# A change to a kernel

A Trainium2 kernel in Tile. Each change is traced through the code before it is run; then its result is given, and at the end why.

## The inputs

From the reference program:

~~~python
D_MODEL = 1024
BATCH = 1
SEQ = 1024
DEPTH = 1
CHUNK = 64
D_MIX = D_MODEL
HEAD_DIM = 64
SGU_WIDTH = D_MIX // 4
SGU_HEADS = SGU_WIDTH // HEAD_DIM
SGU_BLOCK = 128
S5_WIDTH = D_MIX // 4
S5_GROUP = 16
S5_N_GROUPS = S5_WIDTH // S5_GROUP
S5_STATE = 64
S5_DT_MIN = 0.001
S5_DT_MAX = 0.1
ATTN_WIDTH = D_MIX // 2
ATTN_HEADS = ATTN_WIDTH // HEAD_DIM
BAND_CHUNKS = 9
BAND = BAND_CHUNKS * CHUNK
MAX_REL = 256
IN_COLS = 2 * SGU_WIDTH + S5_WIDTH + 3 * ATTN_WIDTH
OUT_NORM_GROUP = 64
N_EXPERT_GROUPS = 4
EXPERTS_PER_GROUP = 4
N_EXPERTS = N_EXPERT_GROUPS * EXPERTS_PER_GROUP
TOP_K = 2
D_EXPERT = D_MODEL // 4
EPS = 1e-6
NEG_INF = -1e30
kernel_name = "hybrid_chunk_causal_parallel_heads_hmoe"
~~~

The reference program's inputs, by name, type and shape:

~~~text
x: float32 [1, 1024, 1024]
norm_mix: float32 [1, 1024]
w_in: float32 [1, 1024, 2304]
sgu_norm: float32 [1, 256]
sgu_w: float32 [1, 4, 128, 128]
sgu_b: float32 [1, 4, 128]
s5_lambda_re: float32 [1, 16, 64]
s5_lambda_im: float32 [1, 16, 64]
s5_log_dt: float32 [1, 16]
s5_b_re: float32 [1, 16, 64, 16]
s5_b_im: float32 [1, 16, 64, 16]
s5_c_re: float32 [1, 16, 16, 64]
s5_c_im: float32 [1, 16, 16, 64]
s5_d: float32 [1, 256]
s5_glu_w: float32 [1, 256, 256]
s5_glu_b: float32 [1, 256]
q_norm: float32 [1, 64]
k_norm: float32 [1, 64]
rel_bias: float32 [1, 8, 513]
out_norm: float32 [1, 1024]
w_out: float32 [1, 1024, 1024]
norm_ffn: float32 [1, 1024]
router_group_w: float32 [1, 1024, 4]
router_group_b: float32 [1, 4]
router_expert_w: float32 [1, 4, 1024, 4]
router_expert_b: float32 [1, 4, 4]
w_gate: float32 [1, 16, 1024, 256]
w_up: float32 [1, 16, 1024, 256]
w_down: float32 [1, 16, 256, 1024]
~~~

## The kernel

This version passes the check below. Parts that the changes do not touch are left out, as marked.

~~~python
import concourse.bass as bass
import concourse.tile as tile
from concourse import mybir
F32 = mybir.dt.float32
F32R = mybir.dt.float32r
BF = mybir.dt.bfloat16
I32 = mybir.dt.int32
AF = mybir.ActivationFunctionType
OP = mybir.AluOpType
AX = mybir.AxisListType
PSUM = bass.MemoryType.PSUM
DRAM = bass.MemoryType.DRAM
S = 1024
D = 1024
KD = 8
NT = 8
NH = 8
NG = 16
NE = 16
EPS = 1e-6
BIG = 1e30
MAGIC_I = 1597463007.0
RND = 12582912.0
SLOTS = 16
FARS = 9
FAR = {"xt", "s5c", "bc_in", "bcm", "s5d", "z5_0", "z5_1", "wsr", "wsh", "vn", "vh", "vl", "oa", "sqa", "w1t", "w1",
       "cs", "cst", "zz", "f5", "w2", "tp5", "yT", "sg5", "sq5", "gluw", "oc", "x2", "h2", "hg", "y", "rwd", "nrel", "zer", "vt"}
def trunk(tc, A, dbg=None, upto="all"):
    nc = tc.nc
    pe, dve, act, pool, sp = nc.tensor, nc.vector, nc.scalar, nc.gpsimd, nc.sync
    stack = []
    def enter(cm):
        stack.append(cm)
        return cm.__enter__()
    consts = enter(tc.tile_pool(name="consts", bufs=1))
    slots = enter(tc.tile_pool(name="slots", bufs=1))
    raws = enter(tc.tile_pool(name="raws", bufs=4))
    small = enter(tc.tile_pool(name="small", bufs=4))
    work = enter(tc.tile_pool(name="work", bufs=2))
    dram = enter(tc.tile_pool(name="dram", bufs=1, space=DRAM))
    region = [None]
    def phase(name):
        if region[0]:
            region[0].__exit__(None, None, None)
            stack.remove(region[0])
        region[0] = tc.tile_pool(name=name, bufs=1, reuse_waits="tile")
        pl = enter(region[0])
        def get(nm, shape, dt=F32, tag="a", bufs=16):
            return pl.tile(shape, dt, name=nm, tag=tag, bufs=bufs)
        return get
    local = phase("proj")
    psum_cm = tc.tile_pool(name="psum", bufs=1, space=PSUM)
    psum = enter(psum_cm)
    def const(name, shape, dt=F32):
        return consts.tile(shape, dt, name=name)
    def slot(name, shape, dt=F32, far=None):
        far = name in FAR if far is None else far
        return slots.tile(shape, dt, name=name, tag="far" if far else "slot", bufs=FARS if far else SLOTS)
    def raw(name, shape, dt=F32):
        return raws.tile(shape, dt, name=name, tag="raw")
    def big(name, shape, dt=F32):
        return psum.tile(shape, dt, name=name, tag="big", bufs=3)
    def acc(name, shape, dt=F32):
        return psum.tile(shape, dt, name=name, tag="acc", bufs=2)
    def bc(ap, shape):
        return ap.to_broadcast(shape)
    def dump(name, view):
        if dbg is not None and name in dbg:
            sp.dma_start(dbg[name], view)
    side = []
    def tick(n=1):
        while n and side:
            try:
                next(side[0])
                n -= 1
            except StopIteration:
                side.pop(0)
    def f32(ap):
        return ap.bitcast(F32)
    def rsqrt_steps(out, ss, n, mean):
        p = out.shape[0]
        h = small.tile([128, 16], F32, name="rq_h", tag="rq_h")
        a = small.tile([128, 16], F32, name="rq_a", tag="rq_a")
        y = small.tile([128, 16], F32, name="rq_y", tag="rq_y")
# ... lines 85 to 96 left out
    def rsqrt(*args):
        for _ in rsqrt_steps(*args):
            pass
    def split(hi, lo, src, eng_lo=None):
        act.activation(hi, src, AF.Copy)
        (eng_lo or dve).tensor_tensor(lo, src, f32(hi), op=OP.subtract)
    def mm3(out, ah, al, bh, bl, first, last):
        pe.matmul(out, ah, bh, start=first, stop=False)
        pe.matmul(out, ah, bl, start=False, stop=False)
        pe.matmul(out, al, bh, start=False, stop=last)
    x = A["x"].rearrange("b s d -> (b s) d")
    xt = {}
    def load_x(tb):
        t = slot("xt", [128, D])
        sp.dma_start(t, x[tb * 128:(tb + 1) * 128, :])
        return t
# ... lines 113 to 116 left out
    def junk():
        return work.tile([128, D], BF, name="junk", tag="w2")
    def bcast_row(name, src, n):
        t = slot(name, [128, n])
        act.dma_start(t, bass.AP(tensor=src.tensor, offset=src.offset, ap=[[0, 128], [1, n]]))
        return t
    gains = const("gains", [128, 3, KD])
    act.dma_start(gains, A["gT"])
    gmix, gout, gffn_ = (gains[:, i] for i in range(3))
    hT = [local(f"hTh{k}", [128, S], F32R) for k in range(KD)]
    lT = [local(f"hTl{k}", [128, S], F32R) for k in range(KD)]
    w_in = A["w_in"]
    def load_w(c0, n, far=()):
        his, los = [], []
        per = 1024 // n
        for r in range(KD // per):
            rw = raw("rw", [128, per, n])
            sp.dma_start(rw, w_in[r * per * 128:(r + 1) * per * 128, c0:c0 + n]
                         .rearrange("(k p) c -> p k c", p=128))
# ... lines 136 to 141 left out
    def proj(out, sel, w, ks=range(KD)):
        his, los = w
        for k in ks:
            mm3(out, hT[k][:, sel], lT[k][:, sel], his[k], los[k], k == ks[0], k == ks[-1])
    gz = []
    rs = const("rs", [128, NT])
    def sgu_proj(tb):
        a = acc("pj", [128, 512])
        proj(a, slice(tb * 128, (tb + 1) * 128), W["sgu"])
        if tb % 2 == 0:
            gz.append(slot("gz", [128, 2, 512]))
        act.activation(gz[tb // 2][:, tb % 2], a, AF.Gelu_apprx_tanh, scale=rs[:, tb:tb + 1])
    W = {}
    xs = {0: load_x(0), 1: load_x(1)}
    for pr in range(4):
# ... lines 157 to 172 left out
        ss = small.tile([128, 2], F32, name="ssx")
# ... lines 174 to 184 left out
    rsx = work.tile([128, NT, 16], F32, name="rsx", tag="w2")
# ... lines 186 to 201 left out
    def sgu():
        for tq in range(2):
            gq_ = gz[2 * tq:2 * tq + 2]
            sv = small.tile([128, 4], F32, name="sv")
            rv = small.tile([128, 4], F32, name="rv")
# ... lines 207 to 235 left out
            so = small.tile([128, 16], F32, name="so")
            ro = small.tile([128, 16], F32, name="ro")
# ... lines 238 to 291 left out
    SC = 6.283185
    def angles(eng, cs, mul, g0, ng, n, t1, t2):
        sh = [128, ng, n]
        m = bc(mul[:, None, :], sh)
        eng.tensor_tensor(t1, bc(f32(tH)[:, g0:g0 + ng, None], sh), m, op=OP.mult)
        eng.tensor_scalar(t2, t1, RND, RND, op0=OP.add, op1=OP.subtract)
        eng.tensor_tensor(t1, t1, t2, op=OP.subtract)
        eng.tensor_tensor(t2, bc(tL[:, g0:g0 + ng, None], sh), m, op=OP.mult)
        eng.tensor_tensor(t1, t1, t2, op=OP.add)
        eng.tensor_scalar(t2, t1, RND, RND, op0=OP.add, op1=OP.subtract)
        eng.tensor_tensor(cs[:, 1], t1, t2, op=OP.subtract)
        eng.tensor_scalar(t1, cs[:, 1], 0.25, None, op0=OP.add)
        eng.tensor_scalar(t2, t1, RND, RND, op0=OP.add, op1=OP.subtract)
        eng.tensor_tensor(cs[:, 0], t1, t2, op=OP.subtract)
        act.activation(cs, cs, AF.Sin, scale=SC)
    ak = const("ak", [128, 2, NG, 9])
# ... lines 308 to 349 left out
    bx, by = bc_in[:, 0], bc_in[:, 1]
# ... lines 351 to 365 left out
    lagd = dram.tile([NG, 16, 15 * 16], F32, name="lagd")
# ... lines 367 to 386 left out
    def s5():
# ... lines 388 to 395 left out
        def powers(b):
            g0 = 4 * b
            t = t_[b] = slot("w1t", [128, 2, 4, 8, 16])
            dve.tensor_tensor(t[:, 0], bc(akr[:, g0:g0 + 4, 0:8, None], sh), bc(P1[:, g0:g0 + 4, None, :], sh), op=OP.mult)
            pool.tensor_tensor(t[:, 1], bc(aki[:, g0:g0 + 4, 0:8, None], sh), bc(P2[:, g0:g0 + 4, None, :], sh), op=OP.mult)
            dve.tensor_tensor(t[:, 0], t[:, 0], t[:, 1], op=OP.add)
        def taps(b):
# ... lines 403 to 416 left out
            tp_[b] = work.tile([128, 4, 128], F32, name="tp5", tag="ohs")
# ... lines 418 to 449 left out
        def outputs(b):
            g0 = 4 * b
            w2 = w2_[b] = slot("w2", [128, 2, 4, 8, 16])
            ar, ai = bc(akr[:, g0:g0 + 4, 1:9, None], sh), bc(aki[:, g0:g0 + 4, 1:9, None], sh)
            p3, p4 = bc(P3[:, g0:g0 + 4, None, :], sh), bc(P4[:, g0:g0 + 4, None, :], sh)
            dve.tensor_tensor(w2[:, 0], ar, p3, op=OP.mult)
            pool.tensor_tensor(w2[:, 1], ai, p4, op=OP.mult)
            dve.tensor_tensor(w2[:, 0], w2[:, 0], w2[:, 1], op=OP.add)
            dve.tensor_copy(w2[0:64, 1], w2[64:128, 0])
            dve.tensor_scalar(w2[64:128, 1], w2[0:64, 0], -1.0, None, op0=OP.mult)
        def result(b):
            g0, w2, f, tp = 4 * b, w2_[b], f_[b], tp_[b]
            py = big("s5y", [128, 4, 8, 16])
            for g in range(4):
                o = py[:, g].rearrange("p i h -> p (i h)")
                for q in range(2):
                    pe.matmul(o, f[:, q, g, :], w2[:, q, g].rearrange("p i h -> p (i h)"), start=(q == 0), stop=False)
                pe.matmul(o, u5[b // 2][:, (g0 + g) % 8, :], tp[:, g, :], start=False, stop=True)
            yo = y5[b // 2][:, :, (b % 2) * 64:(b % 2) * 64 + 64].rearrange("p i (g h) -> p g i h", g=4)
            act.activation(yo, py, AF.Gelu_apprx_tanh)
# ... lines 470 to 513 left out
        for h in range(2):
# ... lines 515 to 517 left out
            s5s = small.tile([128, 8, 2], F32, name="s5s")
            r5s = small.tile([128, 8, 2], F32, name="r5s")
# ... lines 520 to 524 left out
    def qk_proj(name, w):
        out = []
        for tb in range(NT):
            a = acc("pj", [128, 512])
            proj(a, slice(tb * 128, (tb + 1) * 128), w)
            if tb % 2 == 0:
                out.append(slot(name, [128, 2, 512]))
                s16 = small.tile([128, 2, 8], F32, name="s16")
                r16 = small.tile([128, 2, 8], F32, name="r16")
            act.activation(out[-1][:, tb % 2], a, AF.Copy, scale=rs[:, tb:tb + 1])
            sq = work.tile([128, 512], F32, name="sqk", tag="w2")
# ... lines 536 to 552 left out
    def here(name, shape, i):
        return local(name, shape, F32R, tag="x", bufs=6) if i else raws.tile(shape, F32R, name=name, tag="raw")
# ... lines 555 to 586 left out
    for q in range(2):
        t = work.tile([128, 4, 128], F32, name="nb0", tag="ohs")
# ... lines 589 to 593 left out
    def scores(i, hs):
# ... lines 595 to 598 left out
        ps = big("ps", [128, 1024])
        st = local("st", [128, 640], tag="st", bufs=4) if i else st0[:, hs[0] // 4]
        mn = small.tile([128, 4], F32, name="mn")
        at = [off] if len(hs) == 1 else [512 * (h % 2) + n * (q // 2) for q, h in enumerate(hs)]
        for q, h in enumerate(hs):
            rows = slice(64 * (h % 2), 64 * (h % 2) + 64)
            for kp in range(j0 // 2, i // 2 + 1):
                c0, c1 = max(kp * 256, j0 * 128), min(kp * 256 + 256, (i + 1) * 128)
                o = ps[:, at[q] + c0 - off - base:at[q] + c1 - off - base]
                ks = slice(c0 - kp * 256, c1 - kp * 256)
                pe.matmul(o, q2s[i][:, h], kh[h // 4, kp][:, h % 4, ks], start=True, stop=False)
                pe.matmul(o, q2s[i][rows, h], kl[kp][rows, h // 2, ks], start=False, stop=True)
        for q, h in enumerate(hs):
            bias = nbias[h][:, 640 - n:] if i else nb0[h // 4][:, h % 4]
# ... lines 613 to 615 left out
    def soft(i, hs, ps, st, mn):
        n = (min(i, 4) + 1) * 128
        for q, h in enumerate(hs):
            v = st[:, q * n:q * n + n]
            act.activation(v, v, AF.Exp, scale=-1.0, bias=mn[:, q:q + 1], accum_out=ols[i][:, h:h + 1])
    ols, pos = {}, {}
    def swap(i, hs, ps, st, mn):
# ... lines 623 to 626 left out
        if i:
            ph = local("pth", [128, 5, 128], F32R, tag="pth", bufs=2)
            pl = local("ptl", [128, 5, 128], F32R, tag="ptl", bufs=2)
        elif hs[0]:
            pt = slot("pt0", [128, 2, 4, 128], F32R, far=True)
            ph, pl = pt[:, 0], pt[:, 1]
        else:
            ph, pl = (work.tile([128, 4, 128], F32R, name=n_, tag="w2") for n_ in ("pth", "ptl"))
        split(ph[:, :nb], pl[:, :nb], pp[:, :nb])
        return i, hs, ph, pl
    def weighted(i, hs, ph, pl):
# ... lines 638 to 646 left out
        if hs[-1] % 4 == 3:
            oT = work.tile([64, 4, 128], F32, name="ocT", tag="w2")
            act.activation(oT, po, AF.Copy)
            return i, hs[-1] // 4, oT
    def finish(i, hh, oT):
        p2 = acc("po2", [128, 4, 64])
        for q in range(4):
            pe.transpose(p2[:, q], oT[:, q], ident[0:64, 0:64])
        rl = small.tile([128, 4], F32, name="rl")
        dve.reciprocal(rl, ols[i][:, 4 * hh:4 * hh + 4])
        dve.tensor_tensor(oc[i // 2][:, i % 2, hh * 256:hh * 256 + 256].rearrange("p (h c) -> p h c", c=64), p2,
                          bc(rl[:, :, None], [128, 4, 64]), op=OP.mult)
    oTb, woh, wol, rwo, oT = [], [], [], [], {}
    gffn = br = wr = wr2 = None
    def ssm_T(h, q):
        p = acc("oTbp", [128, 4, 128])
        for i in range(4):
            pe.transpose(p[:, i], y5[h][:, 4 * q + i], ident)
        if q == 0:
            oTb.append((slot(f"oTbh{h}", [128, S], F32R), slot(f"oTbl{h}", [128, S], F32R, far=True)))
        oh, ol = (t.rearrange("p (c i) -> p i c", i=8)[:, 4 * q:4 * q + 4] for t in oTb[h])
        split(oh, ol, p)
    def o_norm(p_):
        s16 = small.tile([128, 2, 8], F32, name="s16")
        r16 = small.tile([128, 2, 8], F32, name="r16")
        for t in range(2):
            sq = work.tile([128, 512], F32, name="sqc", tag="w2")
# ... lines 674 to 678 left out
        for t in range(2):
            ov = oc[p_][:, t].rearrange("p (h c) -> p h c", c=64)
            pool.tensor_tensor(ov, ov, bc(r16[:, t, :, None], [128, 8, 64]), op=OP.mult)
    def o_T(tb, ks, get, psum_):
        if ks.start == 0:
            oT[tb] = [get(n_, [128, 6, 128], F32R) for n_ in ("oTh", "oTl")]
        p = psum_("oTp", [128, ks.stop - ks.start, 128])
        for k in range(ks.start, ks.stop):
            src = oa[tb // 4][:, tb % 4, k * 128:(k + 1) * 128] if k < 2 else \
                oc[tb // 2][:, tb % 2, (k - 2) * 128:(k - 1) * 128]
            pe.transpose(p[:, k - ks.start], src, ident)
        split(oT[tb][0][:, ks], oT[tb][1][:, ks], p)
    def w_out_load(k):
        rwo.append(raw("rwo", [128, D]))
        sp.dma_start(rwo[k], A["w_out"][k * 128:(k + 1) * 128, :])
    def w_out_split(k, get, eng=None):
        if k >= len(rwo):
            w_out_load(k)
        h = get("woh", [128, D], F32R)
        l = get("wol", [128, D], F32R)
        act.activation(h, rwo[k], AF.Copy, scale=gout[:, k:k + 1])
        (eng or dve).scalar_tensor_tensor(l, rwo[k], gout[:, k:k + 1], f32(h), op0=OP.mult, op1=OP.subtract)
        woh.append(h)
        wol.append(l)
    def out_steps(h):
# ... lines 704 to 713 left out
        if h == 7:
            gffn = bcast_row("gffn", A["norm_ffn"], D)
            wr = work.tile([128, KD, 20], F32, name="wr", tag="ohs")
# ... lines 717 to 719 left out
    def v_split(p_, ts):
        sh = [128, 2, 512]
        if ts.start == 0:
            vs[p_] = slot("v_h", sh, F32R), local("v_l", sh, F32R, tag="x", bufs=6) if p_ == 3 else \
                slot("v_l", sh, F32R, far=p_ == 2)
        h, l = vs[p_]
        if p_ or ts.start:
            pool.tensor_copy(h[:, ts], vt[p_][:, ts])
            pool.tensor_tensor(l[:, ts], vt[p_][:, ts], f32(h[:, ts]), op=OP.subtract)
        else:
            split(h[:, ts], l[:, ts], vt[p_][:, ts])
    plan = [(i, tuple(range(h, h + g))) for i in range(NT) for g in ({0: 4, 1: 2}.get(i, 1),) for h in range(0, NH, g)]
    prep, sc, sw, fin, last = None, {}, {}, None, len(plan)
    one = const("one", [128, 1])
    st0 = None
    for tb in range(NT):
        if tb in (1, 2, 3):
            for _ in (k_T, q_T, k_T)[tb - 1](int(tb == 3)) or ():
                pass
        if tb in (4, 5):
            n = tb - 4
            if n == 0:
                st0 = slot("st0", [128, 2, 512])
                ols[0] = small.tile([128, 8], F32, name="ol")
# ... lines 744 to 758 left out
    tick(100)
    local = phase("attn")
    for h in range(NH):
        nbias.append(local("nbias", [128, 640], tag="nb", bufs=8))
    for c0, c1 in ((384, 640), (0, 384)):
        for h, t in enumerate(nbias):
# ... lines 765 to 772 left out
    with tc.manual_schedule(engines=four):
        for n in range(2, last + 3):
            i, hs = plan[n] if n < last else (NT, (n - last,))
            h = hs[0]
            if 2 <= n - 2 < last:
                sw[n - 2] = swap(*sc[n - 2])
            if 2 <= n - 1 < last:
                soft(*sc[n - 1])
            if n < last:
                if h == 0:
                    ols[i] = small.tile([128, 8], F32, name="ol")
                sc[n] = (i, hs) + scores(i, hs)
            if fin:
                finish(*fin)
                fin = None
            if n != 4:
                fin = weighted(*sw[n - 2 if n < 4 else n - 3])
            if 0 < i < NT - 1 and h in (0, 4):
                prep = (k_T if h else q_T)(i + 1)
            if prep:
                next(prep, None)
            if (i, h) in ((1, 4), (2, 6), (6, 0)):
                v_split({1: 1, 2: 2, 6: 3}[i], slice(0, 2))
            if n == 3:
                v_split(0, slice(1, 2))
            if i in (2, 4, 6) and h == 0:
                oc.append(slot("oc", [128, 2, 512]))
            if (i, h) in ((1, 2), (1, 4), (2, 5), (2, 6)):
                ssm_T(i // 2, int((i, h) in ((1, 4), (2, 6))))
            if i in (2, 4, 6) and h == 4:
                side.append(o_norm(i // 2 - 1))
            tick(2 if i >= NT - 1 else 1)
            if i == 7:
                out_steps(h)
        finish(*fin)
        tick(100)
    if dbg is not None and "o_c" in dbg:
        for q in range(4):
            sp.dma_start(dbg["o_c"].rearrange("(t p) c -> p t c", p=128)[:, 2 * q:2 * q + 2], oc[q])
    local = phase("out")
    out = A["out"]
    h2d = dram.tile([S, D], F32, name="h2d")
    lg = const("lg", [128, NT, 20])
    def room(name, shape, dt=F32):
        return slot(name, shape, dt, far=True)
    wgu, wd = A["w_gu"], A["w_down"]
    class Expert:
        def __init__(self, e):
            self.e = e
            self.g = {}
            self.d = {}
        def fetch_gu(self, i, get, q=sp):
            t = get("rwg", [128, D])
            q.dma_start(t.rearrange("p (k c) -> p k c", k=2),
                        wgu[self.e].rearrange("(p k) c -> p k c", k=8)[:, 2 * i:2 * i + 2, :])
            self.g[i] = [t]
        def fetch_gu4(self, get, q=sp):
            for i in range(4):
                self.fetch_gu(i, get, q)
        def fetch_d2(self, q=sp):
            for r in range(2):
                t = raw("rwd", [128, D])
                q.dma_start(t, wd[self.e, r * 128:(r + 1) * 128, :])
                self.d[r] = [t]
        def hi(self, which, i, get=slot):
            pc = getattr(self, which)[i]
            pc.append(get(which + "h", [128, D], F32R))
            act.activation(pc[1], pc[0], AF.Copy)
        def lo(self, which, i, eng, get=None):
            pc = getattr(self, which)[i]
            t = (get or (local if which == "g" else room))(which + "l", [128, D], F32R)
            eng.tensor_tensor(t, pc[0], f32(pc[1]), op=OP.subtract)
            pc[0] = t
        def gu(self, k, r):
            l, h = self.g[k // 2]
            return [t[:, (k % 2) * 512:(k % 2) * 512 + 512].rearrange("p (m c) -> p m c", m=2)
                    [:, :, r * 128:(r + 1) * 128] for t in (h, l)]
        def dn(self, r, ns):
            l, h = self.d[r]
            return h[:, ns], l[:, ns]
    order = [4 * (i % 4) + i // 4 for i in range(NE)]
    X = [Expert(e) for e in order]
    xrs, x2s, x2p, x2T, r1s, lgp, accs = {}, {}, {}, {}, {}, {}, {}
    def o_load(tb):
        xrs[tb] = slot("xr", [128, D])
        sp.dma_start(xrs[tb], x[tb * 128:(tb + 1) * 128, :])
    def o_mm(tb, nb, ks):
        oh, ol_ = oT[tb]
        tsl = slice(tb * 128, (tb + 1) * 128)
        ns = slice(nb * 512, nb * 512 + 512)
        for k in ks:
            if k == 0:
                accs[nb] = acc("pj", [128, 512])
            if k in (2, 3):
                ah, al = oTb[k - 2][0][:, tsl], oTb[k - 2][1][:, tsl]
            else:
                kk = k if k < 2 else k - 2
                ah, al = oh[:, kk], ol_[:, kk]
            mm3(accs[nb], ah, al, woh[k][:, ns], wol[k][:, ns], k == 0, k == KD - 1)
            if k == KD - 1:
                if nb == 0:
                    x2s[tb] = slot("x2", [128, D], far=False)
                dve.tensor_tensor(x2s[tb][:, ns], accs[nb], xrs[tb][:, ns], op=OP.add)
    def x2_T(tb, q):
        if q == 0:
            x2p[tb] = big("x2p", [128, KD, 128])
            x2T[tb] = [slot(n_, [128, KD, 128], F32R) for n_ in ("x2Th", "x2Tl")]
            r1s[tb] = small.tile([128, 6], F32, name="r1")
        ks = slice(4 * q, 4 * q + 4)
        for k in range(4 * q, 4 * q + 4):
            pe.transpose(x2p[tb][:, k], x2s[tb][:, k * 128:(k + 1) * 128], ident)
        act.activation(junk()[:, 0:512], x2s[tb][:, q * 512:q * 512 + 512], AF.Square, accum_out=r1s[tb][:, q:q + 1])
        split(x2T[tb][0][:, ks], x2T[tb][1][:, ks], x2p[tb][:, ks])
        if q == 0:
            dve.tensor_scalar(r1s[tb][:, 0:1], r1s[tb][:, 0:1], D * EPS, None, op0=OP.add)
    def x2_norm(tb, between=None):
        e0, s1, h, hk, a, y = (r1s[tb][:, i:i + 1] for i in range(6))
        dve.tensor_scalar(h, s1, e0, 1.0 / D, op0=OP.add, op1=OP.mult)
        dve.tensor_scalar(y.bitcast(I32), h.bitcast(I32), -0.5, MAGIC_I, op0=OP.mult, op1=OP.add)
        dve.tensor_scalar(hk, h, -1.0 / 8192, None, op0=OP.mult)
        for hh, c in ((h, -3.0), (h, -12.0), (hk, 0.09375)):
            if c > 0 and between:
                between()
            dve.scalar_tensor_tensor(a, y, hh, y, op0=OP.mult, op1=OP.mult)
            dve.scalar_tensor_tensor(y, a, c, y, op0=OP.add, op1=OP.mult)
        r1s[tb] = y
    def logits(tb):
        a = lgp[tb] = big("lgp", [128, 512])
        for k, low in [(k, 0) for k in range(KD - 1)] + [(k, 1) for k in range(KD)] + [(KD - 1, 0)]:
            n = 20 if low else 40
            pe.matmul(a[0:n, 0:128], wr2[:, k, 0:n], x2T[tb][low][:, k], start=(k == 0 and not low),
                      stop=(k == KD - 1 and not low))
    def logits_T(tb):
        a = lgp[tb]
        ls = small.tile([40, 128], F32, name="ls", bufs=2)
        dve.tensor_copy(ls, a[0:40, 0:128])
        pe.transpose(a[:, 256:296], ls, ident[0:40, 0:40])
    def logits_add(tb):
        a = lgp[tb]
        dve.scalar_tensor_tensor(lg[:, tb], a[:, 256:276], r1s[tb], br, op0=OP.mult, op1=OP.add)
        dve.scalar_tensor_tensor(lg[:, tb], a[:, 276:296], r1s[tb], lg[:, tb], op0=OP.mult, op1=OP.add)
    def x2_out(tb):
        tsl = slice(tb * 128, (tb + 1) * 128)
        sp.dma_start(out[tsl, :], x2s[tb])
        if dbg is not None and "x2" in dbg:
            sp.dma_start(dbg["x2"][tsl, :], x2s[tb])
    h2s = {}
    def h2_in(tb, q):
        if q == 0:
            h2s[tb] = slot("h2", [128, D])
        cs = slice(q * 512, q * 512 + 512)
        pool.tensor_tensor(h2s[tb][:, cs], x2s[tb][:, cs], gffn[:, cs], op=OP.mult)
    def h2_out(tb):
        h2 = h2s[tb]
        for q in range(2):
            cs = slice(q * 512, q * 512 + 512)
            act.activation(h2[:, cs], h2[:, cs], AF.Copy, scale=r1s[tb])
        sp.dma_start(h2d[tb * 128:(tb + 1) * 128, :], h2)
    def rt(name, shape, dt=F32):
        return consts.tile(shape, dt, name=name)
# ... lines 933 to 958 left out
    EARLY = NT - 2
    exs, rkp = {}, []
    def choose(ts):
        T = ts.stop - ts.start
        if ts.start == 0:
            carve["t"] = slot("rtc", [128, 1024])
        carve["o"] = 0
        v = lg[:, ts].rearrange("p t (a c) -> p t a c", c=4)
        sh = [128, T, 5, 4]
        cm = tmp([128, T * 5, 16]).rearrange("p a (i j) -> p a i j", i=4)
        mx = tmp([128, T, 5])
        ex = tmp(sh)
        vf = v.rearrange("p t a c -> p (t a) c")
        sq = [128, T * 5, 4, 4]
        rank = tmp([128, T * 5, 4])
        dve.tensor_tensor(cm, bc(vf[:, :, None, :], sq), bc(vf[:, :, :, None], sq), op=OP.subtract)
        yield
        dve.tensor_reduce(mx, v, axis=AX.X, op=OP.max)
        dve.tensor_tensor(cm, cm, bc(thr[:, None], sq), op=OP.is_gt)
        yield
        dve.tensor_tensor(ex, v, bc(mx[:, :, :, None], sh), op=OP.subtract)
        dve.tensor_reduce(rank, cm, axis=AX.X, op=OP.add)
        act.activation(ex, ex, AF.Exp)
        yield
        rv = rank.rearrange("p (t a) c -> p t a c", a=5)
        ohg = tmp([128, T, 4])
        dve.tensor_scalar(ohg, rv[:, :, 0], 0.0, None, op0=OP.is_equal)
        s4_ = [128, T, 4, 4]
        dve.scalar_tensor_tensor(sel[:, ts].rearrange("p t (g e) -> p t g e", g=4), rv[:, :, 1:5], 2.0,
                                 bc(ohg[:, :, :, None], s4_), op0=OP.is_lt, op1=OP.mult)
        exs[ts.start] = ex
    def places_in(ts):
        if not rkp:
            rkp.append(big("rkp", [128, 2, 512]))
        T = ts.stop - ts.start
# ... lines 994 to 997 left out
        if ts.start == 0:
            pe.matmul(pf, tri, sf, start=True, stop=False)
            for s_ in range(1, T):
                pe.matmul(pf[:, s_ * NE:], ones, sf[:, :(T - s_) * NE], start=False, stop=(s_ == T - 1))
        else:
            for t in range(T):
                o = pf[:, t * NE:(t + 1) * NE]
                for s_ in range(ts.start + t):
                    pe.matmul(o, ones, sel[:, s_], start=(s_ == 0), stop=False)
                pe.matmul(o, tri, sel[:, ts.start + t], start=False, stop=True)
        dve.tensor_tensor(rk[:, ts], pf.rearrange("p (t e) -> p t e", e=NE), base, op=OP.add)
    def gates(ts):
        T = ts.stop - ts.start
        ex = exs[ts.start]
        g, m = gat[:, ts], meta[:, ts]
        gs = tmp([128, T, 2])
        dve.tensor_reduce(gs[:, :, 0], ex[:, :, 0], axis=AX.X, op=OP.add)
        dve.tensor_tensor(g.rearrange("p t (a c) -> p t a c", c=4), ex[:, :, 1:5],
                          sel[:, ts].rearrange("p t (a c) -> p t a c", c=4), op=OP.mult)
        yield
        dve.tensor_reduce(gs[:, :, 1], g, axis=AX.X, op=OP.add)
        dve.tensor_tensor(gs[:, :, 0], gs[:, :, 0], gs[:, :, 1], op=OP.mult)
        yield
        dve.reciprocal(gs[:, :, 0], gs[:, :, 0])
        dve.tensor_tensor(g, g, bc(gs[:, :, 0:1], [128, T, NE]), op=OP.mult)
        yield
        dve.tensor_copy(m[:, :, :, 2], g)
        dve.tensor_tensor(g, g, m[:, :, :, 2], op=OP.subtract)
        dve.tensor_copy(m[:, :, :, 3], g)
        yield
        dve.tensor_tensor(g, g, m[:, :, :, 3], op=OP.subtract)
        dve.tensor_copy(m[:, :, :, 4], g)
    def bank():
        return ps2.tile([128, 512], F32, name="hp")
    def spots(tiles, cols, tag, b=None):
        n_ = len(tiles)
        mp = (b or bank())[:, 256:266].rearrange("p (i m) -> p i m", i=2)[:, :n_, cols]
        for i, c in enumerate(tiles):
            for t in range(NT):
                pe.matmul(mp[:, i], c.oh[:, t], meta[:, t, c.ex.e, cols], start=(t == 0), stop=(t == NT - 1))
        mt = small.tile([128, 2, 6], F32, name=tag, tag="mt", bufs=8)[:, :n_]
        dve.tensor_copy(mt[:, :, cols], mp)
        return mt
    def index(tiles, mt):
        ix = small.tile([128, 2, 1], I32, name="ix", bufs=8)[:, :len(tiles)]
        dve.tensor_tensor(ix, mt[:, :, 0:1], mt[:, :, 1:2], op=OP.add)
        for i, c in enumerate(tiles):
            c.ix = ix[:, i]
    def weight(tiles, mt):
        dve.tensor_tensor(mt[:, :, 5:6], mt[:, :, 2:3], mt[:, :, 3:4], op=OP.add)
        dve.tensor_tensor(mt[:, :, 5:6], mt[:, :, 5:6], mt[:, :, 4:5], op=OP.add)
        for i, c in enumerate(tiles):
            c.gate = mt[:, i, 5:6]
    def places(tiles, b=None):
        mt = spots(tiles, slice(0, 5), "mt", b)
        index(tiles, mt)
        weight(tiles, mt)
    def pair_find(x_):
        sh = [128, NT, 128]
        x_.oh = work.tile(sh, BF, name="ohp", tag="ohs")
        dve.tensor_tensor(x_.oh, bc(sio[:, None, :], sh), bc(rkm[:, :, x_.e:x_.e + 1], sh), op=OP.is_equal)
    def pair_meta(x_):
        m = rkc[:, :, x_.e]
        x_.pm = small.tile([128, NT, 2, 5], BF, name="pm", bufs=2)
        for c in range(2):
            pool.tensor_tensor(x_.pm[:, :, c], meta[:, :, x_.e, 0:5], bc(m[:, :, c:c + 1], [128, NT, 5]), op=OP.mult)
    def pair_places(x_, b):
        mp = b[:, 256:266].rearrange("p (i m) -> p i m", i=2)
        for t in range(NT):
            pe.matmul(mp, x_.oh[:, t], x_.pm[:, t], start=(t == 0), stop=(t == NT - 1))
        mt = small.tile([128, 2, 6], F32, name="mt", tag="mt", bufs=8)
        dve.tensor_copy(mt[:, :, 0:5], mp)
        return mt
    class Tile:
        def __init__(self, ex, rke=None, banks=("gup1", "hgp0")):
            self.ex, self.rke, self.banks = ex, rke, banks
            self.hg = self.th = self.y = None
            self.py = {}
        def find(self, ts=slice(0, NT)):
            if ts.start == 0:
                self.oh = work.tile([128, NT, 128], BF, name="ohs", tag="ohs")
            sh = [128, ts.stop - ts.start, 128]
            dve.tensor_tensor(self.oh[:, ts], bc(sio[:, None, :], sh), bc(self.rke[:, ts], sh), op=OP.is_equal)
        def gather(self):
            if not self.hg:
                self.room()
            pool.indirect_dma_start(out=self.hg, out_offset=None, in_=h2d[:, :],
                                    in_offset=bass.IndirectOffsetOnAxis(ap=self.ix, axis=0))
        def room(self):
            self.hg = slot("hg", [128, D])
        def rows(self, q):
            if q == 0:
                self.hp = [None, None]
            self.hp[q] = ps2.tile([128, 4, 128], F32, name=f"hgp{q}")
            for k in range(4):
                pe.transpose(self.hp[q][:, k], self.hg[:, 4 * q + k:D:8], ident)
        def rows_hi(self, q):
            if q == 0 and not self.th:
                self.th, self.tl = (slot(n_, [128, KD, 128], F32R) for n_ in ("hgh", "hgl"))
            act.activation(self.th[:, 4 * q:4 * q + 4], self.hp[q], AF.Copy)
        def rows_lo(self, q):
            ks = slice(4 * q, 4 * q + 4)
            dve.tensor_tensor(self.tl[:, ks], self.hp[q], f32(self.th[:, ks]), op=OP.subtract)
        def rows_split(self, q):
            self.rows_hi(q)
            self.rows_lo(q)
        def gate_up(self, r, k0=0, k1=KD):
            if k0 == 0:
                self.a = ps2.tile([128, 4, 128], F32, name=self.banks[r])[:, 0:2]
                if r == 0:
                    self.a0 = self.a
            for k in range(k0, k1):
                mm3(self.a, self.th[:, k], self.tl[:, k], *self.ex.gu(k, r), k == 0, k == KD - 1)
        def silu(self, r):
            a = self.a if r else self.a0
            if r == 0:
                self.sg, self.hh = {}, {}
            self.sg[r] = work.tile([128, 2, 128], F32, name="sg", tag="w2")
            act.activation(self.sg[r][:, 0], a[:, 0], AF.Silu)
        def gated(self, r):
            a = self.a if r else self.a0
            dve.scalar_tensor_tensor(self.sg[r][:, 1], a[:, 1], self.gate, self.sg[r][:, 0], op0=OP.mult, op1=OP.mult)
        def hid(self, r):
            if r == 0:
                self.hb = bank()
                self.p2 = self.hb[:, 0:256].rearrange("p (r c) -> p r c", r=2)
            pe.transpose(self.p2[:, r], self.sg[r][:, 1], ident)
        def hid_hi(self, r):
            self.hh[r] = work.tile([128, 2, 128], F32R, name="hh", tag="hh", bufs=4)
            act.activation(self.hh[r][:, 0], self.p2[:, r], AF.Copy)
        def hid_lo(self, r):
            dve.tensor_tensor(self.hh[r][:, 1], self.p2[:, r], f32(self.hh[r][:, 0]), op=OP.subtract)
        def hid_split(self, r):
            self.hid_hi(r)
            self.hid_lo(r)
        def down(self, r, nb):
            ns = (slice(0, 512), slice(512, 768), slice(768, 1024))[nb]
            if r == 0:
                self.py[nb] = ps2.tile([128, ns.stop - ns.start], F32, name=f"yp{nb}"), ns
            mm3(self.py[nb][0], self.hh[r][:, 0], self.hh[r][:, 1], *self.ex.dn(r, ns), r == 0, r == 1)
        def copy(self, nb):
            if nb == 0 and not self.y:
                self.y = slot("y", [128, D], far=self is not T0[0])
            p, ns = self.py[nb]
            if nb == 1:
                dve.tensor_copy(self.y[:, ns], p)
            else:
                act.activation(self.y[:, ns], p, AF.Copy)
        def put(self):
            pool.indirect_dma_start(out=out[:, :], out_offset=bass.IndirectOffsetOnAxis(ap=self.ix, axis=0),
                                    in_=self.y, in_offset=None, compute_op=OP.add)
        def whole(self):
            self.th, self.tl = (slot(n_, [128, KD, 128], F32R) for n_ in ("hgh", "hgl")) if not self.th else (self.th, self.tl)
            ps = [(b_, bank() if b_ is None else ps2.tile([128, 512], F32, name=b_)) for b_ in (None, "hgp0", "hgp1")]
            cut = [(p.rearrange("p (k c) -> p k c", k=4)[:, 0:k1 - k0], k0, k1) for (_, p), (k0, k1) in zip(ps, ((0, 2), (2, 5), (5, KD)))]
            for p, k0, k1 in cut:
                for k in range(k0, k1):
                    pe.transpose(p[:, k - k0], self.hg[:, k:D:8], ident)
            for p, k0, k1 in cut:
                split(self.th[:, k0:k1], self.tl[:, k0:k1], p)
            self.gate_up(0)
            self.silu(0)
            self.gated(0)
            self.gate_up(1, 0, 6)
            self.hid(0)
            self.hid_split(0)
            self.gate_up(1, 6)
            self.silu(1)
            self.gated(1)
            self.down(0, 0)
# ... lines 1168 to 1171 left out
            for nb in range(3):
                self.down(1, nb)
                self.copy(nb)
            self.put()
    def ranks(e):
        return rk[:, :, e:e + 1]
    T0 = [Tile(x_, ranks(x_.e), ("gup0", "gup1")) for x_ in X]
    T1 = [Tile(x_) for x_ in X]
    early, late = slice(0, EARLY), slice(EARLY, NT)
    o_load(0)
    with tc.manual_schedule(engines=four | {mybir.EngineType.SP}):
        for tb in range(NT):
            po = tb - 1
            if tb + 1 < NT:
                o_load(tb + 1)
            if tb == 0:
                for k in range(KD):
                    if k > 1:
                        w_out_split(k, local)
                    if k == KD - 1:
                        o_T(1, slice(0, 6), local, big)
                    for nb in range(2):
                        o_mm(0, nb, (k,))
                dve.tensor_tensor(wr, wr, bc(gffn_[:, :, None], [128, KD, 20]), op=OP.mult)
                split(wr2[:, :, 0:20], wr2[:, :, 20:40], wr)
                side.append(o_norm(3))
                continue
            o_mm(tb, 0, range(4))
            tick(2)
            if tb == 1:
                x2_T(0, 0)
                h2_in(0, 0)
            x2_T(po, 1)
            h2_in(po, 1)
            x2_out(po)
            x2_norm(po)
            if tb == 1:
                for i in range(4):
                    X[0].fetch_gu(i, raw)
            if tb == NT - 1:
                for i in (2, 3):
                    X[0].hi("g", i)
                    X[0].lo("g", i, dve if i == 3 else pool)
                X[0].fetch_d2()
                X[1].fetch_gu(0, slot)
                X[1].fetch_gu(1, room)
                X[1].fetch_gu(2, room)
            o_mm(tb, 0, range(4, KD))
            tick(2)
            logits(po)
            h2_out(po)
            o_mm(tb, 1, range(4))
            logits_T(po)
            logits_add(po)
            if 0 < tb < NT - 1:
                o_T(tb + 1, slice(0, 6), local, big)
            if tb == NT - 2:
                for i in (0, 1):
                    X[0].hi("g", i, room)
                    X[0].lo("g", i, dve if i else pool, room)
                side.extend((choose(early), gates(early)))
            if tb == NT - 1:
                tick(100)
                places_in(early)
                T0[0].find(early)
            x2_T(tb, 0)
            h2_in(tb, 0)
            tick(2)
            o_mm(tb, 1, range(4, KD))
            tick(2)
        x2_T(tb, 1)
        h2_in(tb, 1)
        X[1].fetch_gu(3, local)
        X[2].fetch_gu(0, local)
        X[2].fetch_gu(1, local)
        x2_out(tb)
        X[1].fetch_d2()
        logits(tb)
        x2_norm(tb, lambda: logits_T(tb))
        h2_out(tb)
        X[2].fetch_gu(2, local)
        X[2].fetch_gu(3, local)
        logits_add(tb)
        side.append(choose(late))
        tick(100)
        places_in(late)
        T0[0].find(late)
    psum_cm.__exit__(None, None, None)
    stack.remove(psum_cm)
    ps2 = enter(tc.tile_pool(name="ps2", bufs=1, space=PSUM))
    def count(n, **k):
        return nc.values_load(cnt[0:1, order[n]:order[n] + 1], min_val=0, max_val=S, **k)
    def second(n):
        with tc.If(count(n, engines=(mybir.EngineType.Pool,)) > 128):
            T1[n].gather()
    def warm(n, b):
        jp, z = ps2.tile([128, 512 if b == "yp0" else 256], F32, name=b), small.tile([128, 1], F32, name="z", bufs=2)
        for i in range(n):
            pe.matmul(jp, T0[0].oh[:, 0], T0[0].oh[:, 0:jp.shape[1] // 128], start=(i == 0), stop=(i == n - 1))
        act.activation(z, jp[:, 0:1], AF.Silu, scale=0.0)
        return z
    with tc.manual_schedule(engines=four):
        X[0].hi("d", 0)
        X[0].hi("d", 1)
        z0 = warm(6, "yp0")
        mt = spots([T0[0]], slice(0, 2), "mt")
        index([T0[0]], mt)
        T0[0].gather()
        X[3].fetch_gu(0, local, pool)
        z1 = warm(40, "yp2")
        side.append(gates(late))
        tick(100)
        dve.tensor_scalar(rka, rk, 1.0 / 128, -63.5 / 128, op0=OP.mult, op1=OP.add)
        dve.tensor_scalar(rka, rka, RND, RND, op0=OP.add, op1=OP.subtract)
        dve.scalar_tensor_tensor(rkm, rka, -128.0, rk, op0=OP.mult, op1=OP.add)
        sh = [128, NT, NE, 2]
        dve.tensor_tensor(rkc, bc(rka[:, :, :, None], sh), bc(sio[:, None, None, 0:2], sh), op=OP.is_equal)
        X[0].lo("d", 0, pool, local)
        pair_meta(X[1])
        pair_find(X[1])
        mt = pair_places(X[1], bank())
        index((T0[1], T1[1]), mt)
        T0[1].gather()
        weight((T0[1], T1[1]), mt)
        mt = spots([T0[0]], slice(2, 5), "mg")
        cnp = ps2.tile([128, NE], F32, name="yp1")
        for t in range(NT):
            pe.matmul(cnp, ones, sel[:, t], start=(t == 0), stop=(t == NT - 1))
        for q in range(2):
            T0[0].rows(q)
        weight([T0[0]], mt)
        for q in range(2):
            T0[0].rows_split(q)
        dve.tensor_scalar(cnt[:, 0:NE], cnp, z0, z1, op0=OP.max, op1=OP.max)
        dve.tensor_reduce(cnt[:, NE:NE + 1], cnp, axis=AX.X, op=OP.max)
        T1[0].rke = small.tile([128, NT, 1], F32, name="re_", bufs=2)
        dve.tensor_scalar(T1[0].rke, ranks(order[0]), -128.0, None, op0=OP.add)
        T1[0].find()
        X[3].fetch_gu(1, local, act)
        for n, e in enumerate(order):
            t, x_ = T0[n], X[n]
            x1, t1 = (X[n + 1], T0[n + 1]) if n + 1 < NE else (None, None)
            x2_, t2 = (X[n + 2], T0[n + 2]) if n + 2 < NE else (None, None)
            def ahead(i):
                if n + 3 < NE and (n or i > 1):
                    X[n + 3].fetch_gu(i, local)
            if n:
                x_.hi("d", 1)
                x_.lo("d", 0, dve, room)
            x_.lo("d", 1, dve, room if n else local)
            if x2_:
                x2_.fetch_d2()
            if x1:
                x1.hi("g", 0)
                if t2:
                    pair_meta(x2_)
                    pair_find(x2_)
                x1.lo("g", 0, pool)
                ahead(0)
                x1.hi("g", 1)
                x1.lo("g", 1, pool)
                ahead(1)
            t.gate_up(0)
            t.silu(0)
            t.gated(0)
            if x1:
                x1.hi("g", 2)
                x1.lo("g", 2, dve)
                ahead(2)
                x1.hi("g", 3)
            t.gate_up(1, 0, 6)
            t.hid(0)
            t.gate_up(1, 6)
            v = count(n)
            if not x1:
                most = nc.values_load(cnt[0:1, NE:NE + 1], min_val=0, max_val=S)
            t.hid_split(0)
            t.silu(1)
            t.gated(1)
            if t1:
                t1.rows(0)
                t1.rows(1)
                t1.rows_hi(0)
                t1.rows_hi(1)
            if t2:
                mt = pair_places(x2_, t.hb)
            if x1:
                x1.lo("g", 3, dve)
                ahead(3)
            t.down(0, 0)
            t.hid(1)
            t.hid_split(1)
            if t1:
                t1.rows_lo(0)
            if x1:
                x1.hi("d", 0)
            if t2:
                index((t2, T1[n + 2]), mt)
                weight((t2, T1[n + 2]), mt)
                t2.gather()
            if n == 0:
                places([T1[0]], t.hb)
                second(0)
            if t1:
                second(n + 1)
                t1.rows_lo(1)
            for nb in (1, 2):
                t.down(0, nb)
            for nb in range(3):
                t.down(1, nb)
                t.copy(nb)
            t.put()
            with tc.If(v > 128):
                T1[n].whole()
        with tc.If(most > 256):
            for n, e in enumerate(order):
                v = count(n)
                with tc.If(v > 256):
                    x_ = Expert(e)
                    x_.fetch_gu4(local)
                    x_.fetch_d2()
                    for i in range(4):
                        x_.hi("g", i)
                        x_.lo("g", i, dve)
                    for r in range(2):
                        x_.hi("d", r)
                        x_.lo("d", r, dve)
                    r_ = small.tile([128, NT, 1], F32, name="re_", bufs=2)
                    dve.tensor_scalar(r_, ranks(e), -128.0, None, op0=OP.add)
                    with tc.For_i(256, v, 128):
                        dve.tensor_scalar(r_, r_, -128.0, None, op0=OP.add)
                        more = Tile(x_, r_)
                        more.find()
                        places([more])
                        more.gather()
                        more.whole()
    return stack
def layout(inputs):
    import numpy as np
    i = {k: np.asarray(v) for k, v in inputs.items()}
    f = np.ascontiguousarray
    o = {"x": i["x"], "w_in": i["w_in"][0]}
    lr, li = i["s5_lambda_re"][0].T, i["s5_lambda_im"][0].T
    o["lam2"] = np.stack([np.concatenate([lr, lr]), np.concatenate([li, li])], 1)
    br, bi = (i[n][0].transpose(1, 0, 2) for n in ("s5_b_re", "s5_b_im"))
    cr, ci = (i[n][0].transpose(2, 0, 1) for n in ("s5_c_re", "s5_c_im"))
    o["bc2"] = np.stack([np.concatenate(p) for p in ((br, bi), (bi, br), (cr, ci), (ci, cr))], 1)
    o["log_dt"] = i["s5_log_dt"][0]
    o["s5_dT"] = i["s5_d"][0].reshape(16, 16).T
    o["glu_w"] = i["s5_glu_w"][0]
    o["glu_b"] = i["s5_glu_b"][0]
    o["sgu_norm"] = i["sgu_norm"][0]
    o["sgu_bT"] = i["sgu_b"][0].T
    o["sgu_wT"] = i["sgu_w"][0].transpose(2, 0, 1)
    o["qk2"] = np.stack([np.concatenate([i[n][0]] * 2) for n in ("q_norm", "k_norm")], 1)
    o["norm_ffn"] = i["norm_ffn"][0]
    o["gT"] = np.stack([i[n][0].reshape(8, 128).T for n in ("norm_mix", "out_norm", "norm_ffn")], 1)
    o["w_out"] = i["w_out"][0]
    o["w_router"] = np.concatenate([i["router_group_w"][0], i["router_expert_w"][0].transpose(1, 0, 2).reshape(D, 16)], 1)
    o["b_router"] = np.concatenate([i["router_group_b"][0], i["router_expert_b"][0].reshape(16)])
    o["w_gu"] = np.concatenate([i["w_gate"][0], i["w_up"][0]], 2)
    o["w_down"] = i["w_down"][0]
    rb = i["rel_bias"][0]
    rx = np.concatenate([np.repeat(rb[:, 512:], 639 - 255, axis=1), rb[:, 129:512][:, ::-1]], axis=1)
    o["relT"] = np.stack([rx[:, 127 - q:767 - q] for q in range(128)], 1)
    return {k: f(v) for k, v in o.items()}
def kernel(**inputs):
    import concourse.bacc as bacc
    from concourse.bass_utils import run_bass_kernel_spmd
    nc = bacc.Bacc("TRN2", target_bir_lowering=False, num_devices=1)
    arrays, A = {}, {}
    for name, a in layout(inputs).items():
        arrays[f"in_{name}"] = a
        A[name] = nc.dram_tensor(f"in_{name}", a.shape, mybir.dt.from_np(a.dtype), kind="ExternalInput").ap()
    A["out"] = nc.dram_tensor("out_0", (S, D), F32, kind="ExternalOutput").ap()
    with tile.TileContext(nc) as tc:
        for cm in reversed(trunk(tc, A)):
            cm.__exit__(None, None, None)
    r = run_bass_kernel_spmd(nc, [arrays], core_ids=[0])
    return r.results[0]["out_0"].reshape(1, S, D)
~~~

## The check

Each version is built for the chip and then run in the instruction-level simulator with its race detector on. The run must end, and the outputs must be finite and agree with the reference within bounds. A version can fail by a data race, a semaphore race, a deadlock, NaN or inf, wrong values, a read of memory that it has not written, or a refusal by the build. The simulator fills memory that was never written with NaN and refuses most reads of bytes that still belong to an earlier tile. Tile gives a tile its slot at its first write; tiles of one tag take their slots in the order in which the code first writes them, while other ready work may be reordered; a deadlock over slots is found when the kernel is built. The race detector takes semaphore waits and drains, with what follows from them, as order. Queue order serves between TensorE's matmuls and transposes, except in the row-tile case below; on another engine it does not order a compute instruction's write after an earlier compute instruction's read, whatever the distance. It also counts as data races, when nothing orders them, two engines on one PSUM bank and 32-partition quadrant, reads included; two matmuls from different row tiles of one tiling mode into one bank and quadrant; and two Pool instructions in which different Q7 cores both read or both write the same 16 partitions, the cores being counted from each operand's start partition. A wait on an engine's compute instruction covers its earlier compute instructions. Most reads of SBUF or PSUM bytes last written under another tensor's name are refused, padding included.

## Change 1, to the kernel above

~~~diff
--- before.py
+++ after.py
@@ -831,16 +831,16 @@
                 self.fetch_gu(i, get, q)
         def fetch_d2(self, q=sp):
             for r in range(2):
-                t = raw("rwd", [128, D])
+                t = (room if r else raw)("rwd", [128, D])
                 q.dma_start(t, wd[self.e, r * 128:(r + 1) * 128, :])
                 self.d[r] = [t]
         def hi(self, which, i, get=slot):
             pc = getattr(self, which)[i]
             pc.append(get(which + "h", [128, D], F32R))
             act.activation(pc[1], pc[0], AF.Copy)
-        def lo(self, which, i, eng, get=None):
+        def lo(self, which, i, eng):
             pc = getattr(self, which)[i]
-            t = (get or (local if which == "g" else room))(which + "l", [128, D], F32R)
+            t = pc[0].bitcast(F32R)
             eng.tensor_tensor(t, pc[0], f32(pc[1]), op=OP.subtract)
             pc[0] = t
         def gu(self, k, r):
@@ -1103,9 +1103,10 @@
             self.rows_lo(q)
         def gate_up(self, r, k0=0, k1=KD):
             if k0 == 0:
-                self.a = ps2.tile([128, 4, 128], F32, name=self.banks[r])[:, 0:2]
+                b = ps2.tile([128, 4, 128], F32, name=self.banks[r])
+                self.a = b[:, 0:2]
                 if r == 0:
-                    self.a0 = self.a
+                    self.a0, self.b0 = self.a, b.rearrange("p a b -> p (a b)")
             for k in range(k0, k1):
                 mm3(self.a, self.th[:, k], self.tl[:, k], *self.ex.gu(k, r), k == 0, k == KD - 1)
         def silu(self, r):
@@ -1228,7 +1229,7 @@
             if tb == NT - 2:
                 for i in (0, 1):
                     X[0].hi("g", i, room)
-                    X[0].lo("g", i, dve if i else pool, room)
+                    X[0].lo("g", i, dve if i else pool)
                 side.extend((choose(early), gates(early)))
             if tb == NT - 1:
                 tick(100)
@@ -1286,7 +1287,7 @@
         dve.scalar_tensor_tensor(rkm, rka, -128.0, rk, op0=OP.mult, op1=OP.add)
         sh = [128, NT, NE, 2]
         dve.tensor_tensor(rkc, bc(rka[:, :, :, None], sh), bc(sio[:, None, None, 0:2], sh), op=OP.is_equal)
-        X[0].lo("d", 0, pool, local)
+        X[0].lo("d", 0, pool)
         pair_meta(X[1])
         pair_find(X[1])
         mt = pair_places(X[1], bank())
@@ -1317,8 +1318,8 @@
                     X[n + 3].fetch_gu(i, local)
             if n:
                 x_.hi("d", 1)
-                x_.lo("d", 0, dve, room)
-            x_.lo("d", 1, dve, room if n else local)
+                x_.lo("d", 0, dve)
+            x_.lo("d", 1, dve)
             if x2_:
                 x2_.fetch_d2()
             if x1:
@@ -1354,7 +1355,7 @@
                 t1.rows_hi(0)
                 t1.rows_hi(1)
             if t2:
-                mt = pair_places(x2_, t.hb)
+                mt = pair_places(x2_, t.b0)
             if x1:
                 x1.lo("g", 3, dve)
                 ahead(3)
~~~

### Trace

1. The hunks, in order.
 - `fetch_d2`: the `r = 1` half of `w_down` goes from `raws` (tag "raw", 4 buffers) to `room`, so to `slots` tag "far" (9 buffers). The `r = 0` half stays in "raw".
 - `lo`: the `get` argument goes. The residual is written over the fetched tile through `pc[0].bitcast(F32R)`, with no new tile.
 - `gate_up`: the whole bank tile is kept as `b`, and `b0` is a [128, 512] view of the `r = 0` bank.
 - Block `tb == NT - 2`: `lo` of gate/up parts 0 and 1 no longer takes two "far" slots.
 - Preamble: `X[0].lo("d", 0, pool)` no longer takes a `local` slot.
 - Loop head: `lo` of `d` 0 and 1 no longer takes `room` or `local` slots.
 - `pair_places(x2_, t.b0)`: the 10 columns 256:266 move from the `hp` bank (`t.hb`) to the first gate/up bank, `gup0` for `T0`.

2. Is the in-place subtraction legal? `eng.tensor_tensor(t, pc[0], f32(pc[1]), op=OP.subtract)` has output and first input at the same addresses, both 4 bytes wide and in the same order. Each element is read and written at its own place. `tensor_tensor` has no two-port mode, by the Trainium skill's VectorE page, so no second port writes another half early. The old `hi` read, `act.activation(pc[1], pc[0], AF.Copy)`, must precede the overwrite. `lo` reads `pc[1]`, which that activation writes, so the true dependency orders them. The bytes stay under the same tile, so no foreign-name read arises. This closes for values.

3. What does it do to lifetimes? Before, `pc[0]` became a new tile, and the fetched tile had its last access in `lo`. Now `pc[0] = t` is a view of the fetched tile. `gu` unpacks `l, h = self.g[k // 2]`, and `mm3` feeds both to the matmuls. So the fetched tile's last accessor becomes a matmul of `gate_up`, and its slot frees only after that. Tile's release of a tile depends on all its accessors.

4. PSUM view. `gup0` holds 4 x 128 fp32 = 512 values = one 2 KiB bank. `self.a` is columns 0:256 and `b0[:, 256:266]` lies beside it. `pair_places` starts with `start=(t == 0)`, which clears written-bits for the whole bank, but the `a0` group ended at `k == KD - 1` of `gate_up(0)`. `silu(0)` and `gated(0)` read `a0` before `pair_places` in code order, and the later PE writes must wait for them under Tile's same-bank tracking. The cleared bits leave the data intact. `T1` uses `gup1` and `hgp0`, so `T1[n].whole()` does not touch `gup0`. The next `gup0` tile is first written by `T0[n + 1].gate_up(0)`, after the copy in `pair_places`. This place holds.

5. Raw slots, traced by number. Pool: `raws = enter(tc.tile_pool(name="raws", bufs=4))`, with every `raw(...)` on tag "raw". In the out phase the earlier users are the `rwo` tiles of `w_out_split`, finished with at `tb == 0`. At `tb == 1`: `for i in range(4): X[0].fetch_gu(i, raw)`. The four `rwg` tiles of expert 0 take all four buffers. Nothing in the diff changes this call.

6. At `tb == NT - 2 = 6`, parts 0 and 1 have `hi` into "far" and `lo`, now in place: buffers 0 and 1 remain held. At `tb == 7`, parts 2 and 3 likewise: buffers 2 and 3 remain held. All four residuals will be read by `T0[0].gate_up(0)` and `gate_up(1)`, and again by `T1[0].whole()`, which uses the same `self.ex`. So no "raw" buffer is free before those matmuls.

7. Immediately after those `lo` calls at `tb == 7` comes `X[0].fetch_d2()`. Its `r = 0` trip runs `(room if r else raw)("rwd", [128, D])`, i.e. `raw`, and `q.dma_start(t, wd[...])` on SP is the first write. It is the fifth tile of a tag with four buffers, so it needs a release of an `rwg` tile. In the old code the two `lo` calls just before it, with those at `tb == 6`, had freed all four.

8. Who can give that release? The first trip of the expert loop: PE `t.gate_up(0)`, `t.gate_up(1, 0, 6)`, `t.gate_up(1, 6)`, and then `T1[0].whole()` inside `tc.If(v > 128)`. What must come before them? In the third manual block ACT begins with `X[0].hi("d", 0)`, which reads the `rwd` tile of `r = 0`. The manual block makes ACT keep the written order, and `T0[0].rows_split(q)` sits behind that activation on ACT. `gate_up(0)` needs `self.th` from `rows_hi`, which is on ACT. So: the DMA waits for a slot, the slot for `gate_up`, `gate_up` for `rows_hi`, `rows_hi` for `hi("d", 0)`, and `hi("d", 0)` for the DMA.

9. Could another order on ACT escape? The last accessors of `rwg` include the matmuls of `T1[0].whole()`, in the `If` after `t.down(0, 0)`. `down` reads `self.ex.dn(r, ns)`, i.e. the `rwd` tile and its high part. PE keeps program order in this manual block, so even with ACT reordered the release follows a matmul that needs the DMA. SP adds a second loop: SP is among the manually scheduled engines of the `tb` block, and `h2_out`'s `sp.dma_start(h2d[...], h2)` for the last `tb` is queued behind the blocked fetch, while `T0[0].gather()` reads `h2d`. The cycle holds on every schedule.

10. Remaining places. The `r = 1` fetch into "far" is no relief for the `r = 0` one, being a different tag. A full "far" count cannot be formed, since `sgu`, `out_steps` and others are partly left out. It is not needed. For later experts `rwg` comes from `local` ("a", 16 buffers) or `slot`/`room`, where in-place residuals reduce the number of tiles per expert. No space growth appears: no pool got more buffers.

11. Weighing: the in-place arithmetic closes for values, and the moved PSUM columns close. The fault traced here is the "raw" tag: four live `rwg` tiles of expert 0 against the fifth allocation in `X[0].fetch_d2()`, whose data the release itself depends on. It is certain on every schedule, uses printed lines only, and would be met while the kernel is built, before any value is computed. The forecast is a deadlock over slots.

Verdict before the run: it deadlocks (chance of passing: 3 in 100).

### Result

The version deadlocked.

~~~text
DeadlockException: Deadlock detected!
Tile rwd_5734 (needed by I-5735, InstDMACopy from kernel.py::835) is waiting for a slot of tag 'raw' of pool 'raws' (bufs=4); all of that tag's slots are held by rwg_4932, rwg_4934, rwg_4936, rwg_4938.
If the tiles on a line above must be live at the same time, raise bufs= for their tag or give some of them another tag.
  line 1448, in kernel: with tile.TileContext(nc) as tc:
~~~

## Why change 1 failed

Another version passed the same check. Against the failing version (the hunks that bear on the fault; 6 others are left out):

~~~diff
--- before.py
+++ after.py
@@ -831,16 +831,16 @@
                 self.fetch_gu(i, get, q)
         def fetch_d2(self, q=sp):
             for r in range(2):
-                t = (room if r else raw)("rwd", [128, D])
+                t = raw("rwd", [128, D])
                 q.dma_start(t, wd[self.e, r * 128:(r + 1) * 128, :])
                 self.d[r] = [t]
         def hi(self, which, i, get=slot):
             pc = getattr(self, which)[i]
             pc.append(get(which + "h", [128, D], F32R))
             act.activation(pc[1], pc[0], AF.Copy)
-        def lo(self, which, i, eng):
+        def lo(self, which, i, eng, get=None):
             pc = getattr(self, which)[i]
-            t = pc[0].bitcast(F32R)
+            t = (get or (local if which == "g" else room))(which + "l", [128, D], F32R)
             eng.tensor_tensor(t, pc[0], f32(pc[1]), op=OP.subtract)
             pc[0] = t
         def gu(self, k, r):
@@ -1229,7 +1229,7 @@
             if tb == NT - 2:
                 for i in (0, 1):
                     X[0].hi("g", i, room)
-                    X[0].lo("g", i, dve if i else pool)
+                    X[0].lo("g", i, dve if i else pool, room)
                 side.extend((choose(early), gates(early)))
             if tb == NT - 1:
                 tick(100)
~~~

The message names `rwd_5734`, waiting for tag 'raw' (`bufs=4`), whose four slots are held by four `rwg` tiles. Those are the tiles of `X[0].fetch_gu(i, raw)`, issued at `tb == 1`.

In the failing version `lo` does `t = pc[0].bitcast(F32R)` and `pc[0] = t`. The residual therefore lives in the fetched tile, and `gu` hands it to the matmuls of `gate_up`. All four tiles stay live until expert 0's last use. `X[0].fetch_d2()` at `tb == NT - 1` writes its `r = 0` tile with `raw`, a fifth tile of a four-buffer tag.

The release needs work that itself needs this load: the `gate_up` matmuls of `T1[0].whole()` are the last readers of the gate/up tiles, and in the code they follow `t.down(0, 0)` of `T0[0]`, which reads the `rwd` data. The `X[0].hi("d", 0)` that opens the next ACT block also waits on the load.

The rule is the code's slot count together with the message: a tag's tiles need a free slot at first write.

The repair restores `lo` with a separate tile, so the subtraction is the last access of each `rwg` tile and the slots free before `fetch_d2`. That cures the cycle. Restoring `raw` for both `rwd` tiles is compatible with it, since all four slots are then free.

On a chip. The build stops while the instructions are being ordered, so no program exists and nothing reaches a chip.

The trace in hindsight. The forecast was right. Steps 5 to 9 decided it: four live `rwg` tiles, a fifth write to tag "raw", and a release that depends on that write. The message confirms the tag, the count of four and the holders. Step 6's "likewise" is loose: at `tb == 7` `hi` of parts 2 and 3 takes the default `slot`, so tag "slot" and not "far"; the count of "raw" holders does not change. The cycle's exact path (ACT order or `whole`) is not in the message; both are in printed lines: `t.down(0, 0)` ahead of `T1[n].whole()` in the loop, and `hi("d", 0)` ahead of `rows_split`. Step 4's PSUM move, `pair_places(x2_, t.b0)`, is not settled by what is shown: the failing build stopped before any run, and six hunks of the passing version are left out. In-place subtraction from step 2 was not run past the build.

To carry over. When a change makes a result live in its input's buffer, recount the live tiles of that buffer's tag up to the new last reader, and check whether a later load of the same tag must land before that reader can run.
